# A change to a kernel

A Trainium2 kernel in raw Bass. Each change is traced through the code before it is run; then its result is given, and at the end why.

## The inputs

From the reference program:

~~~python
D_MODEL = 1024
BATCH = 1
SEQ = 128
DEPTH = 2
DEC_BATCH = 1
DEC_SEQ = 256
PAST_LEN = 128
GRID_W = 64
CHUNK = 128
Q_BLOCK = 128
SGU_GROUPS = 4
SGU_WIDTH = 256
MLA_HEADS = 4
MLA_Q_LORA = 256
MLA_KV_LORA = 128
MLA_NOPE = 64
MLA_ROPE = 32
MLA_V = 64
NA_HEADS = 4
NA_HEAD_DIM = 64
NA_WIN_ROWS = 8
NA_WIN_COLS = 16
DIFF_HEADS = 4
DIFF_QK_DIM = 64
DIFF_V_DIM = 2 * DIFF_QK_DIM
N_BRANCHES = 4
PEER_HEADS = 8
PEER_N_KEYS = 128
PEER_N_EXPERTS = PEER_N_KEYS * PEER_N_KEYS
PEER_KEY_DIM = 256
PEER_TOPK = 16
PEER_TOKEN_BLOCK = 128
ROPE_THETA = 10000.0
LN_EPS = 1e-6
NEG_BIG = -1e30
DEEPNORM_ALPHA = (2 * DEPTH) ** 0.25
DEEPNORM_BETA = (8 * DEPTH) ** -0.25
SPLITS = (SGU_WIDTH, SGU_WIDTH,
          MLA_Q_LORA, MLA_KV_LORA, MLA_ROPE,
          NA_HEADS * NA_HEAD_DIM, NA_HEADS * NA_HEAD_DIM, NA_HEADS * NA_HEAD_DIM,
          DIFF_HEADS * 2 * DIFF_QK_DIM, DIFF_HEADS * 2 * DIFF_QK_DIM, DIFF_HEADS * DIFF_V_DIM)
IN_WIDTH = sum(SPLITS)
~~~

The reference program's inputs, by name, type and shape:

~~~text
x_prompt: float32 [1, 128, 1024]
x_sample: float32 [1, 256, 1024]
cache_mla_ckv: float32 [1, 2, 128, 128]
cache_mla_krope: float32 [1, 2, 128, 32]
cache_na_k: float32 [1, 2, 128, 4, 64]
cache_na_v: float32 [1, 2, 128, 4, 64]
cache_diff_k: float32 [1, 2, 128, 4, 128]
cache_diff_v: float32 [1, 2, 128, 4, 128]
c: float32 [1, 1024]
c_ctx: float32 [1024]
w_mod: float32 [2, 1024, 6144]
b_mod: float32 [2, 6144]
w_in: float32 [2, 1024, 3232]
sgu_norm_g: float32 [2, 256]
sgu_w: float32 [2, 4, 128, 128]
sgu_b: float32 [2, 4, 128]
mla_q_norm_g: float32 [2, 256]
mla_w_uq: float32 [2, 256, 384]
mla_kv_norm_g: float32 [2, 128]
mla_w_ukv: float32 [2, 128, 512]
na_rpb: float32 [2, 4, 15, 31]
diff_lambda_q1: float32 [2, 64]
diff_lambda_k1: float32 [2, 64]
diff_lambda_q2: float32 [2, 64]
diff_lambda_k2: float32 [2, 64]
diff_norm_g: float32 [2, 128]
w_branch_a: float32 [2, 256, 1024]
w_branch_b: float32 [2, 256, 1024]
w_branch_c: float32 [2, 256, 1024]
w_branch_d: float32 [2, 512, 1024]
w_gate: float32 [2, 1024, 4096]
b_gate: float32 [2, 4096]
w_out: float32 [2, 1024, 1024]
ln1_g: float32 [2, 1024]
ln1_b: float32 [2, 1024]
peer_w_q: float32 [2, 1024, 2048]
peer_subkeys: float32 [2, 8, 2, 128, 128]
peer_u: float32 [2, 16384, 1024]
peer_v: float32 [2, 16384, 1024]
ln2_g: float32 [2, 1024]
ln2_b: float32 [2, 1024]
~~~

## The kernel

This version passes the check below. Parts that the changes do not touch are left out, as marked.

~~~python
from contextlib import ExitStack
import math
import numpy as np
import concourse.bass as bass
from concourse import mybir
F32 = mybir.dt.float32
I32 = mybir.dt.int32
U32 = mybir.dt.uint32
ALU = mybir.AluOpType
ACT = mybir.ActivationFunctionType
AX = mybir.AxisListType
P = 128
D = 1024
KD = D // P
DEPTH = 2
NT = 3
GRID_W = 64
EPS = 1e-6
ALPHA = (2 * DEPTH) ** 0.25
HEADS = 4
NOPE, ROPE, MV = 64, 32, 64
MQK = NOPE + ROPE
NA_D = 64
DQK, DV = 64, 128
PH, TOPK, NKEYS = 8, 16, 128
NEXP = NKEYS * NKEYS
KSEL = PH * TOPK
NEG_BIG = -1e30
LOWEST = -3.0e38
IN_W = 3232
AU, AV, CQ, CKV, KR, NQ, NK, NV, DQ, DK, DVO = 0, 256, 512, 768, 896, 928, 1184, 1440, 1696, 2208, 2720
C_CKV, C_KR, C_NK, C_NV, C_DK, C_DV, C_W = 0, 128, 160, 416, 672, 1184, 1696
OUT_A, OUT_B, OUT_C, OUT_D = 0, 256, 512, 768
R_SG, R_KVG, R_DG, R_LAM, R_L1G, R_W = 0, 256, 384, 512, 768, 2816
C_BM, C_BG, C_SB, C_QG, C_LI, C_LO, C_L2, COLS = 0, 48, 80, 84, 86, 88, 89, 105
K_ID, K_MA, K_IO, K_C16, K_S16, K_C32, K_S32, K_EPS, K_ON, K_W = 0, 128, 384, 400, 432, 464, 528, 592, 593, 594
W_SLOT = 1024
W_RING = 6
TT_FIRST = [0, 3, 7, 11]
B_NQ, B_NK, B_DQ, B_DK, TT_BLOCKS = 3, 5, 7, 11, 15
TT_SRC = [[CQ, CQ + 128, CKV], [NQ, NQ + 128, NK, NK + 128],
          [DQ + 128 * i for i in range(4)], [DK + 128 * i for i in range(4)]]
TT_CACHE = {0: [(2, C_CKV)], 1: [(2, C_NK), (3, C_NK + 128)], 3: [(i, C_DK + 128 * i) for i in range(4)]}
BRANCH_K = [2, 2, 2, 4]
HEAD_LAG = 2
P_BUFS = 6
SMALL_UQ, SMALL_KV = 0, 1
S_UKV, S_SW = 0, 512
STAGES = [(0, (0,)), (0, (1, 2)), (1, (0,)), (1, (1, 2))]
LATENT, CONTEXT = (1, 3), (0, 2)
EXPERT_TILES = [(0, 0), (0, 1), (0, 2), (1, 0), (1, 1), (1, 2)]
TILE_NO = {lt: n for n, lt in enumerate(EXPERT_TILES)}
TILES = len(EXPERT_TILES)
ALL_EXPERTS = KSEL * TILES
SMALL = 8
TIGHT = (0, 3)
def pair(n):
    return 2 if n in TIGHT else 1
STEP_EXPERTS = [tuple(range(KSEL * n + k, KSEL * n + k + pair(n))) for n in range(TILES) for k in range(0, KSEL, pair(n))]
ALL_STEPS = len(STEP_EXPERTS)
STEP_OF = {e: g for g, es in enumerate(STEP_EXPERTS) for e in es}
FIRST_STEP = [STEP_OF[KSEL * n] for n in range(TILES)] + [ALL_STEPS]
def done_at(tight, packed):
    out = []
    for g, es in enumerate(STEP_EXPERTS):
        n = es[0] // KSEL
        at = g + (tight if n in TIGHT else packed)
        out.append(max(at, out[-1] + (g == FIRST_STEP[n])) if out else at)
    return out
GELU_AT, WTS_AT, DIAG_AT, SUM_AT = done_at(1, 1), done_at(2, 1), done_at(3, 2), done_at(4, 2)
PLACES = SUM_AT[-1] + 1
def steps_at(when):
    out = [[] for _ in range(PLACES)]
    for p, g in enumerate(when):
        out[g].append(p)
    return out
GELU_IN, WTS_IN, DIAG_IN, SUM_IN = steps_at(GELU_AT), steps_at(WTS_AT), steps_at(DIAG_AT), steps_at(SUM_AT)
V_LAG = 6
U_SMALL, V_SMALL = 4, 7
RINGS = U_SMALL + V_SMALL
MORE = 5
PACKED = RINGS // 2 + MORE
MORE_AT = 13184
def row_slots():
    slot, use, before, uses, last = {}, {}, {}, {}, {}
    for n in range(TILES):
        for k in range(KSEL):
            e = KSEL * n + k
            if n in TIGHT:
                takes = [("u", e, k % U_SMALL, (k % U_SMALL,)), ("v", e, U_SMALL + k % V_SMALL, (U_SMALL + k % V_SMALL,))]
            else:
                takes = [("uv", e, RINGS + k % PACKED, (2 * (k % PACKED), 2 * (k % PACKED) + 1))]
            for what, e, at, cells in takes:
                key = (what, e)
                slot[key] = at
                uses[at] = use[key] = uses.get(at, 0) + 1
                before[key] = [x for i, x in enumerate(last.get(c) for c in cells) if x and x not in [last.get(c) for c in cells[:i]]]
                for c in cells:
                    last[c] = key
    return slot, use, before
ROW_SLOT, ROW_USE, ROW_BEFORE = row_slots()
def rows_of_dot(e):
    return ("u" if e // KSEL in TIGHT else "uv", e)
def rows_of_sum(e):
    return ("v" if e // KSEL in TIGHT else "uv", e)
M_BANKS = 6
HEAD_GROUPS = 4
HG = PH // HEAD_GROUPS
TOPK_PIECES = 15
BEST_PIECE = 11
def spread(ap, axis, n):
    shape = list(ap.shape)
    shape[axis] = n
    return ap.broadcast_to(shape)
def heads_of(m):
    return [(i, kind, h) for kind in "BCD" for i in range(len(STAGES[m][1])) for h in range(HEADS)]
def head_step(m, w):
    heads = heads_of(m)
    scores = [("s", m, w, n) for n in range(2 if heads[w][1] == "D" else 1)] if w < len(heads) else []
    pt = [("pt", m, w - HEAD_LAG)] if 0 <= w - HEAD_LAG < len(heads) else []
    o = [("o", m, w - HEAD_LAG - 1)] if w > HEAD_LAG else []
    return scores, pt + o
def branch_items(m, b):
    ot = [("ot", m, b, k) for k in range(BRANCH_K[b])]
    out = []
    for half in range(2):
        gates = [("gate", m, b, 4 * half + n) for n in range(4)]
        products = [("br", m, b, 4 * half + n) for n in range(4)]
        if half == 0:
            out += {0: ot, 3: gates + ot}.get(b, ot + gates) + products
        else:
            out += gates + products
    if b == 3:
        out[len(out) // 2:len(out) // 2] = [("ln1_rows", m)] + [("gb", m, q) for q in range(2)]
    return out
def gates_first(m):
    return [("gate", m, 0, n) for n in range(4)]
def middle_order(m):
    heads = heads_of(m)
    per = len(heads) // 3
    for w in range(len(heads) + HEAD_LAG + 1):
        p = min(w // per, 2)
        i = w - p * per
        scores, rest = head_step(m, w)
        if i == 0:
            wait = HEAD_LAG + 1 if p else 0
            steps = per if p < 2 else per + HEAD_LAG + 1
            late = [x for x in branch_items(m, p) if x not in gates_first(m)]
            share = [[] for _ in range(steps)]
            for n, x in enumerate(late):
                share[wait + n * (steps - wait) // len(late)].append(x)
        yield from scores
        yield from share[i]
        yield from rest
def mod_stage(l):
    return CONTEXT[l]
def modt(l, j):
    return ("modt", mod_stage(l), j, l)
def mod_by_vector(l, j):
    return l == 0 and j >= 4
def mod_items(l, parts):
    out, parts = [], list(parts)
    for n, j in enumerate(parts):
        if mod_by_vector(l, j):
            out += [("macc", mod_stage(l), j, k, l) for k in range(2)] + [modt(l, j)]
        else:
            out += [("mod", mod_stage(l), j, l)] + ([modt(l, parts[n - 1])] if n else [])
    return out if mod_by_vector(l, parts[-1]) else out + [modt(l, parts[-1])]
def stage_items(m):
    l, tiles = STAGES[m]
    T = len(tiles)
    blocks = T + (m in LATENT)
    out = [("begin", m)]
    if m in CONTEXT:
        out += mod_items(l, range(4))
    out += [("hT", m, i, q) for i in range(T) for q in range(2)]
    for j in range(7):
        out += [("proj", m, j, i) for i in range(T)]
        if m in CONTEXT:
            out += ([modt(l, 3 + j)] if j else [])
            if j < 6:
                out += [("macc", m, 4 + j, k, l) for k in range(2)] if mod_by_vector(l, 4 + j) else [("mod", m, 4 + j, l)]
    out += [("norms", m)] + gates_first(m)
    out += [("sgu", m, i) for i in range(T)]
    out += [("tt", m, i, g) for i in range(blocks) for g in range(4) if i < T or g in TT_CACHE]
    out += [("mq", m, i) for i in range(T)]
    out += [("kv", m, b) for b in range(blocks)]
    out += [("mqt", m, i) for i in range(T)]
    out += [("mkt", m, b) for b in range(blocks)]
    out += list(middle_order(m)) + [("outs", m)] + branch_items(m, 3)
    out += [("mix", m, j, i) for j in range(2) for i in range(T)]
    for i in range(T):
        out += [("ln1", m, i)] + [("h2T", m, i, q) for q in range(2)]
    out += [("h2", m, i, q) for i in range(T) for q in range(2)]
    for c in range(16):
        out.append(("pq", m, c))
        if m in CONTEXT and c == 3:
            out += mod_items(l, [10]) + mod_items(l, [11])
    out += [("ps", m, i, q) for i in range(T) for q in range(4)]
    out += [("topk", m, i, g, n) for i in range(T) for g in range(HEAD_GROUPS) for n in range(TOPK_PIECES)]
    return out
def work():
    stages = [stage_items(m) for m in range(len(STAGES))]
    latent = STAGES[1][1]
    def proj(j):
        return [("proj", 1, j, i) for i in range(len(latent))]
    begin = [("begin", 1)] + [("hT", 1, i, q) for i in range(len(latent)) for q in range(2)]
    early = begin + [x for j in range(7) for x in proj(j)] + gates_first(1)
    behind = {("proj", 0, 1, 0): begin, gates_first(0)[-1]: proj(0), ("outs", 0): proj(1), ("ln1", 0, 0): proj(2),
              ("ps", 0, 0, 3): proj(3)}
    first = stages[0].index(("topk", 0, 0, 1, 0))
    out, late = [], stages[0][first:]
    for x in stages[0][:first]:
        out += [x] + behind.get(x, [])
    rest = proj(4) + proj(5) + proj(6) + gates_first(1)
    step = -(-len(late) // len(rest))
    for n, x in enumerate(rest):
        out += [x] + late[step * n:step * (n + 1)]
    out += [x for x in stages[1] if x not in early] + stages[2] + stages[3]
    assert len(out) == len(set(out)) == sum(len(x) for x in stages)
    return out
WORK = work()
PLACE = {x: n for n, x in enumerate(WORK)}
def cost(x):
    T = len(STAGES[x[1]][1])
    return {"mod": 7, "modt": 1, "macc": 6, "hT": 1, "proj": 7, "norms": 12 * T, "gate": 1.8 * T, "sgu": 1, "tt": 1,
            "mq": 2, "kv": 1, "mqt": 1, "mkt": 1, "s": 1.5, "pt": 1, "o": 1, "ot": 1, "br": 0.6 * T, "outs": 8, "gb": 1.5,
            "mix": 7, "ln1": 9, "h2T": 2, "h2": 1, "pq": 1.8 * T, "ps": 1, "topk": 12 / HEAD_GROUPS}.get(x[0], 0)
def deal(first, last, steps):
    total = sum(cost(x) for x in WORK[first:last])
    out, done, n = [], 0.0, first
    for i in range(len(steps)):
        while n < last and done < total * (i + 1) / len(steps):
            done += cost(WORK[n])
            n += 1
        out.append(n)
    return out
def schedule():
    at = [0] * PLACES
    begin = [PLACE[("begin", m)] for m in range(4)] + [len(WORK)]
    spare, start = 24, 4
    for m in CONTEXT:
        n0 = TILE_NO[(STAGES[m][0], 0)]
        lo = FIRST_STEP[n0]
        body = range(lo + (start if m else 0), FIRST_STEP[n0 + 1])
        first = begin[m + 1] if m else PLACE[("topk", m, 0, 1, 3)]
        for n in range(lo, body.start):
            at[n] = begin[m + 1]
        for n, place in zip(body, deal(first, PLACE[("topk", m + 1, 0, 0, 0)], body)):
            at[n] = place
        first, last = PLACE[("topk", m + 1, 0, 1, 2)], begin[min(m + 3, 4)]
        body = range(FIRST_STEP[n0 + 1], FIRST_STEP[n0 + (3 if m == 0 else 2)] - spare)
        for n, place in zip(body, deal(first, last, body)):
            at[n] = place
        for n in range(body.stop, min(FIRST_STEP[n0 + 3] + start, PLACES)):
            at[n] = last
    assert at == sorted(at)
    return at
def finish_items(n):
    return [("fsum", n)] + [("fg", n, q) for q in range(2)] + [("fin", n)] + [("fl", n, q) for q in range(4)]
FINISH_AT = {SUM_AT[FIRST_STEP[n + 1] - 1]: n for n in range(TILES)}
def program():
    at, g, out = schedule(), 0, []
    for place in range(len(WORK) + 1):
        while g < len(at) and at[g] <= place:
            out.append(("step", g))
            if g in FINISH_AT:
                out += finish_items(FINISH_AT[g])
            g += 1
        out += WORK[place:place + 1]
    return out
PROGRAM = program()
LATENT_SHARE = {"proj": (1, 1), "mix": (1, 1), "pq": (1, 1), "gate": (1, 1), "br": (1, 1), "ps": (1, 1), "h2": (1, 1),
                "s": (2, 3), "pt": (2, 3), "o": (2, 3), "ot": (2, 3), "tt": (2, 3), "kv": (2, 3), "mqt": (2, 3), "mkt": (2, 3)}
def vector_sums():
    at, out = schedule(), []
    for e in range(ALL_EXPERTS):
        k, place = e % KSEL, at[SUM_AT[STEP_OF[e]]]
        x = WORK[place] if place < len(WORK) else ("end", -1)
        n, of = LATENT_SHARE.get(x[0], (0, 1)) if x[1] in LATENT else (0, 1) if x[0] in ("topk", "norms", "ln1") else (1, 4)
        out.append(SMALL <= k and (k + 1) * n // of > k * n // of)
    return out
VECTOR_SUM = vector_sums()
def by_vector(e):
    return VECTOR_SUM[e]
SUM_NO, _sums = [], {True: 0, False: 0}
for _e in range(ALL_EXPERTS):
    SUM_NO.append(_sums[by_vector(_e)])
    _sums[by_vector(_e)] += 1
def sums_before(e, vector):
    return sum(by_vector(i) == vector for i in range(e))
XN_NO, _made = {}, 0
for _x in WORK:
    if _x[0] == "begin":
        for _i in range(len(STAGES[_x[1]][1])):
            _made += 1
            XN_NO["hT", _x[1], _i] = _made
    elif _x[0] == "ln1":
        _made += 1
        XN_NO["h2T", _x[1], _x[2]] = _made
EXPERT_WORK = ("step", "fsum", "fg", "fin", "fl")
FIXED_BY = {"proj": "a", "gate": "a", "sgu": "v", "mq": "v", "kv": "a", "mqt": "v", "mkt": "a", "pt": "a", "ot": "a",
            "gb": "a", "o": "v", "br": "v", "mix": "v", "fg": "a", "fl": "v"}
def evacuator(x):
    kind = x[0]
    if kind in ("hT", "h2T", "h2", "ps"):
        return "av"[x[3] % 2]
    if kind == "pq":
        return "av"[x[2] % 2]
    if kind in ("mod", "modt"):
        return "a" if x[3] else "v"
    if kind == "tt":
        return "v" if x[3] == 0 else "a"
    if kind == "s":
        i, what, h = heads_of(x[1])[x[2]]
        return "v" if what == "C" and x[1] in LATENT else "p"
    return FIXED_BY[kind]
NO_PSUM = ("begin", "macc", "norms", "outs", "ln1_rows", "ln1", "topk", "step", "fsum", "fin")
ITEMS = [x for x in PROGRAM if x[0] not in NO_PSUM]
INDEX = {x: n for n, x in enumerate(ITEMS)}
EVAC_BY = [evacuator(x) for x in ITEMS]
EVAC_COUNT = []
_seen = {"v": 0, "a": 0, "p": 0}
for _w in EVAC_BY:
    _seen[_w] += 1
    EVAC_COUNT.append(_seen[_w])
ROWS = [x[1:] for x in WORK if x[0] == "s"]
ROW_NO = {x: n for n, x in enumerate(ROWS)}
LOCAL = {x: n - ROW_NO[(x[0], 0, 0)] for n, x in enumerate(ROWS)}
D_HEADS = [x for x in ROWS if heads_of(x[0])[x[1]][1] == "D" and x[2] == 0]
C_HEADS = [x for x in ROWS if heads_of(x[0])[x[1]][1] == "C" and x[0] in LATENT]
SLOTS = []
for _x in WORK:
    _m = _x[1]
    if _x[0] == "mod":
        SLOTS += [("mod", _m, _x[3], _x[2], q) for q in range(4)]
    elif _x[0] == "macc":
        SLOTS += [("mod", _m, _x[4], _x[2], 2 * _x[3] + q) for q in range(2)]
    elif _x[0] == "proj" and _x[3] == 0:
        SLOTS += [("in", _m, _x[2], q) for q in range(4)]
    elif _x[0] == "sgu" and _x[2] == 0:
        SLOTS += [("small", _m, SMALL_KV), ("small", _m, SMALL_UQ)]
    elif _x[0] == "gate":
        SLOTS += [("gate", _m, _x[2], _x[3])]
    elif _x[0] == "br" and _x[3] % 4 == 0:
        SLOTS += [("branch", _m, _x[2], _x[3] // 4, q) for q in range(BRANCH_K[_x[2]] // 2)]
    elif _x[0] == "mix" and _x[3] == 0:
        SLOTS += [("out", _m, _x[2], q) for q in range(4)]
    elif _x[0] == "pq":
        SLOTS += [("pq", _m, _x[2])]
    elif _x[0] == "ps" and _x[2:] == (0, 0):
        SLOTS += [("sub", _m, q) for q in range(2)]
SLOT_OF = {s: n for n, s in enumerate(SLOTS)}
HEAD_SLOTS = W_RING + RINGS * D // W_SLOT
HEAD_LAST = max(n for n, s in enumerate(SLOTS) if s[1] == 0)
W_PLACE, W_USE, W_BEFORE, _last = [], [], [], {}
for _n, _s in enumerate(SLOTS):
    _p = _n % (HEAD_SLOTS if _n <= HEAD_LAST else W_RING)
    W_PLACE.append(_p)
    W_USE.append(1 + W_PLACE[:-1].count(_p))
    W_BEFORE.append(_last.get(_p))
    _last[_p] = _n
PART_NO, _parts = {}, 0
for _s in SLOTS:
    if _s[0] in ("in", "out") or _s[0] == "mod" and not mod_by_vector(_s[2], _s[3]):
        if _s[-1] < 3:
            _parts += 1
            PART_NO[_s] = _parts
def last_item(s):
    m, T = s[1], len(STAGES[s[1]][1])
    if s[0] == "mod":
        return ("modt" if mod_by_vector(s[2], s[3]) else "mod", m, s[3], s[2])
    if s[0] == "in":
        return ("proj", m, s[2], T - 1)
    if s[0] == "small":
        return ("mq", m, T - 1) if s[2] == SMALL_UQ else ("kv", m, T - 1 + (m in LATENT))
    if s[0] == "gate":
        return s
    if s[0] == "branch":
        of = BRANCH_K[s[2]] // 2
        return ("br", m, s[2], 4 * s[3] + 4 // of * (s[4] + 1) - 1)
    if s[0] == "out":
        return ("mix", m, s[2], T - 1)
    if s[0] == "pq":
        return s
    return ("ps", m, T - 1, 2 * s[2] + 1)
PACK = ([("mod", j, q) for j in range(12) for q in range(4)] + [("in", j, q) for j in range(7) for q in range(4)]
        + [("small", q) for q in range(2)] + [("gate", b, n) for b in range(4) for n in range(8)]
        + [("branch", b, h, q) for b in range(4) for h in range(2) for q in range(BRANCH_K[b] // 2)]
        + [("out", j, q) for j in range(2) for q in range(4)] + [("pq", c) for c in range(16)] + [("sub", q) for q in range(2)])
PACK_OF = {s: n for n, s in enumerate(PACK)}
def slot_width(s):
    if s[0] == "small" and s[2] == SMALL_UQ:
        return 768
    if s[0] == "in":
        return 2 * min(512, IN_W - 512 * s[2])
    return W_SLOT
class Views:
    def __init__(self, work, words, T, base):
        latent = T == 2
        N, blocks = T * P, T + latent
        keys = blocks * P
        at = [base]
        def take(n):
            at[0] += n
            return at[0] - n
        def region(o, n):
            assert o + n <= words
            return work[:, o:o + n]
        self.T, self.N, self.blocks = T, N, blocks
        self.hT = region(take(KD * N), KD * N).rearrange("p (k n) -> p k n", k=KD)
        po = take(T * IN_W)
        self.proj = region(po, T * IN_W).rearrange("p (t n) -> p t n", t=T)
        to = take(TT_BLOCKS * keys)
        self.TT = region(to, TT_BLOCKS * keys).rearrange("p (b n) -> p b n", b=TT_BLOCKS)
        self.hold = region(to + B_DQ * keys, 2048 if latent else 256)
        self.VB = region(take(blocks * 256), blocks * 256).rearrange("p (b n) -> p b n", b=blocks)
        self.MQT = region(take(HEADS * N), HEADS * N).rearrange("p (h n) -> p h n", h=HEADS)
        self.MKT = region(take(HEADS * keys), HEADS * keys).rearrange("p (h n) -> p h n", h=HEADS)
        if latent:
            co = take(C_W)
            self.cache = region(co, C_W)
        mo = take(KD * N)
        self.merged = region(mo, KD * N).rearrange("p (k n) -> p k n", k=KD)
        self.MQ = region(mo, T * 384).rearrange("p (t n) -> p t n", t=T)
        self.KB = region(mo + T * 384, blocks * 384).rearrange("p (b h n) -> p b h n", b=blocks, h=HEADS)
        assert T * 384 + blocks * 384 <= KD * N
        so = take(4 * N)
        self.sg = region(so, 4 * N).rearrange("p (n q) -> p n q", n=4)
        if latent:
            outT = [to, to + 2 * N, to + B_NQ * keys, to + B_DQ * keys]
            assert 4 * N <= 3 * keys
            self.nbs = region(take(768), 768).rearrange("p (r n) -> p r n", r=2)
            self.turn = self.nbs.rearrange("p r n -> p (r n)")
            extra = take(2 * 384)
            self.PB = [self.proj[:, r // 2, DQ + 384 * (r % 2):DQ + 384 * (r % 2) + 384] for r in range(4)]
            self.PB += [region(extra + 384 * r, 384) for r in range(2)]
            self.PT = [region(co + o, 384).rearrange("p (b n) -> p b n", b=3) for o in (0, C_DK)]
            bo = take(2048)
            assert bo >= MORE_AT + 2 * MORE * D and to + T * D <= HEAD_BASE
            self.bias = region(bo, 2048).rearrange("p (t h n) -> p t h n", t=2, h=HEADS)
# ... lines 442 to 467 left out
M_WORDS = 25952
HEAD_BASE = 10560
def build(nc, a, outs):
    with ExitStack() as ctx:
        def sb(name, words, dt=F32):
            return ctx.enter_context(nc.sbuf_tensor(name, [P, words], dt))
        def sem(name):
            return ctx.enter_context(nc.semaphore(name))
# ... lines 476 to 486 left out
        bi = sb("bi", 256, U32)[:, :].rearrange("p (r n) -> p r n", r=2)
        gates = sb("gates", NT * KSEL)
        experts = sb("experts", NT * KSEL, I32)
        h2a = sb("h2a", D)
        acc = sb("acc", D)
# ... lines 492 to 494 left out
        wts = sb("wts", SMALL)
        ring = sb("ring", RINGS * D)
        psum = ctx.enter_context(nc.psum_tensor("psum", [P, 8, 512], F32))
        ident = consts[:, K_ID:K_ID + P]
        ones = consts[:, K_ON:K_ON + 1]
        VIEW = [Views(work, M_WORDS, len(tiles), 0 if m else HEAD_BASE) for m, (_, tiles) in enumerate(STAGES)]
        def pair_of_rows(key):
            c = 2 * (ROW_SLOT[key] - RINGS) * D
            return ring[:, c:c + 2 * D] if c + 2 * D <= RINGS * D else work[:, MORE_AT + c - 2 * (RINGS // 2) * D:MORE_AT + c - 2 * (RINGS // 2) * D + 2 * D]
        def row(what, e):
            if e // KSEL in TIGHT:
                c = ROW_SLOT[(what, e)] * D
                return ring[:, c:c + D]
            both = pair_of_rows(("uv", e))
            return both[:, 0:D] if what == "u" else both[:, D:2 * D]
        def weights(n, width):
            p = W_PLACE[n]
            if p < W_RING:
                return wring[:, p * W_SLOT:p * W_SLOT + width]
            return ring[:, (p - W_RING) * W_SLOT:(p - W_RING) * W_SLOT + width]
        def h2_of(t):
            return h2a[:, :] if t == 0 else VIEW[LATENT[0]].h2[:, t - 1, :]
# ... lines 517 to 529 left out
        best_ready, gate_exp, experts_ready = sem("best_ready"), sem("gate_exp"), sem("experts_ready")
        got = [sem(f"got{i}") for i in range(RINGS + PACKED)]
        dots_ready, gelu_ready, wts_ready, diags_made, rows_added, rows_acc = (
            sem(n) for n in ("dots_ready", "gelu_ready", "wts_ready", "diags_made", "rows_added", "rows_acc"))
        sums_ready, sums_free = sem("sums_ready"), sem("sums_free")
        def bank(name):
            return psum[:, INDEX[name] % M_BANKS, :]
        def full(eng, name):
            eng.wait_ge(psum_full, INDEX[name] + 1)
        def evacuated(eng, name):
            n = INDEX[name]
            eng.wait_ge({"v": dve_evac, "a": act_evac, "p": probs_ready}[EVAC_BY[n]], probs_count(name) if EVAC_BY[n] == "p" else EVAC_COUNT[n])
        def probs_count(name):
            return ROW_NO[name[1:]] + 1
        def all_evacuated(eng, names_):
            for who in "va":
                last = [n for n in names_ if EVAC_BY[INDEX[n]] == who]
                if last:
                    evacuated(eng, max(last, key=lambda n: INDEX[n]))
        def key_blocks(m):
            return list(range(VIEW[m].blocks))
        with nc.Block() as block:
# ... lines 552 to 579 left out
            def _(pe):
                pe.wait_ge(setup_loaded, 16 * 7)
                pe.wait_ge(silu_done, 1)
                def slot(s, k):
                    n = SLOT_OF[s]
                    pe.wait_ge(w_ready[W_PLACE[n]], 16 * W_USE[n])
                    return weights(n, slot_width(s)).rearrange("p (k n) -> p k n", k=k)
                def room(name):
                    if INDEX[name] >= M_BANKS:
                        evacuated(pe, ITEMS[INDEX[name] - M_BANKS])
                    return bank(name)
                def expert_step(g):
                    for e in [e for p in SUM_IN[g] for e in STEP_EXPERTS[p] if not by_vector(e)]:
                        if e % KSEL == 0 and e:
                            pe.wait_ge(sums_free, e // KSEL)
                        pe.wait_ge(got[ROW_SLOT[rows_of_sum(e)]], 16 * ROW_USE[rows_of_sum(e)])
                        pe.wait_ge(diags_made, SUM_NO[e] + 1)
                        for q in range(2):
                            last = nc.tensor.matmul(psum[:, 6 + q, :], wdiag[:, SUM_NO[e] % SMALL, :], row("v", e)[:, 512 * q:512 * (q + 1)],
                                                    start=(e % KSEL == 0), stop=False)
                        last.then_inc(rows_added, 1)
                def expert_work(it):
# ... lines 602 to 604 left out
                    elif kind == "fsum":
                        pe.wait_ge(rows_acc, sums_before(KSEL * (n + 1), True))
                        for q in range(2):
                            last = nc.tensor.matmul(psum[:, 6 + q, :], ident, acc[:, 512 * q:512 * (q + 1)], start=False, stop=True)
# ... lines 609 to 620 left out
                for it in PROGRAM:
# ... lines 622 to 627 left out
                    T, N = v.T, v.N
# ... lines 629 to 856 left out
            def _(act):
                act.wait_ge(setup_loaded, 16 * 7)
                nc.scalar.activation(silu, silu, ACT.Silu).then_inc(silu_done, 1)
                def taken(ins):
                    return ins.then_inc(act_evac, 1)
                sq, psq = [0], [0]
                def square_roots(width, scale):
                    sq[0] += 1
                    act.wait_ge(sq_in, sq[0])
                    nc.scalar.activation(stat[:, 16:16 + width], stat[:, 0:width], ACT.Sqrt,
                                         bias=consts[:, K_EPS:K_EPS + 1], scale=scale).then_inc(sq_out, 1)
                def expert_step(g):
                    for p in GELU_IN[g]:
                        es = STEP_EXPERTS[p]
                        act.wait_ge(dots_ready, es[-1] + 1)
                        s = es[0] % SMALL
                        nc.scalar.activation(acts[:, s:s + len(es)], dots[:, s:s + len(es)], ACT.Gelu).then_inc(gelu_ready, 1)
                    for p in DIAG_IN[g]:
                        act.wait_ge(wts_ready, p + 1)
                        for e in STEP_EXPERTS[p]:
                            if by_vector(e):
                                continue
# ... lines 879 to 897 left out
                def shift_scale(it, sh, sc):
                    kind, m, i, q = it
                    l, tiles = STAGES[m]
                    c = min(tiles[0], 1)
                    full(act, it)
                    evacuated(act, modt(l, 3 if kind == "hT" else 9))
                    for k in range(4):
                        n = 4 * q + k
                        last = nc.scalar.activation(VIEW[m].hT[:, n, i * P:(i + 1) * P], bank(it)[:, k * P:(k + 1) * P], ACT.Identity,
                                                    bias=modT[l][:, sh + n, c:c + 1], scale=modT[l][:, sc + n, c:c + 1])
                    taken(last)
                for it in PROGRAM:
# ... lines 910 to 915 left out
                    T, N = v.T, v.N
# ... lines 917 to 1037 left out
                    elif kind == "topk" and it[4] == BEST_PIECE:
                        t = tiles[it[2]]
                        act.wait_ge(best_ready, HEAD_GROUPS * TILE_NO[(l, t)] + it[3] + 1)
                        gt = gates[:, t * KSEL + it[3] * HG * TOPK:t * KSEL + (it[3] + 1) * HG * TOPK]
                        nc.scalar.activation(gt, gt, ACT.Exp).then_inc(gate_exp, 1)
            @block.vector
            def _(dve):
                dve.wait_ge(setup_loaded, 16 * 7)
                steps = [0]
                def step(ins):
                    steps[0] += 1
                    ins.then_inc(dve_step, 1)
                def sync():
                    dve.wait_ge(dve_step, steps[0])
                def link(ins):
                    step(ins)
                    sync()
                def taken(ins):
                    return ins.then_inc(dve_evac, 1)
                sq, psq = [0], [0]
                def roots(width):
                    sync()
                    sq[0] += 1
                    dve.sem_inc(sq_in, 1)
                    dve.wait_ge(sq_out, sq[0])
                    link(nc.vector.reciprocal(stat[:, 32:32 + width], stat[:, 16:16 + width]))
                bn = stat[:, 160:256]
                def mean_var(slot_, src, width):
                    nb = (width + 511) // 512
                    part = bn[:, 12 * (slot_ % 3):12 * (slot_ % 3) + 6 * nb]
                    for i in range(nb):
                        step(nc.vector.bn_stats(part[:, 6 * i:6 * i + 6], src[:, i * (width // nb):(i + 1) * (width // nb)]))
                    sync()
                    link(nc.vector.bn_aggr(bn[:, 36 + 2 * slot_:38 + 2 * slot_], part))
                    step(nc.vector.tensor_copy(stat[:, slot_:slot_ + 1], bn[:, 37 + 2 * slot_:38 + 2 * slot_]))
                def expert_step(g):
                    for e in [e for p in SUM_IN[g] for e in STEP_EXPERTS[p] if by_vector(e)]:
                        add_row(e)
                    if g < ALL_STEPS:
                        n = STEP_EXPERTS[g][0] // KSEL
                        l, t = EXPERT_TILES[n]
                        if g == FIRST_STEP[n]:
                            m = [n_ for n_, (l_, ts) in enumerate(STAGES) if l_ == l and t in ts][0]
                            evacuated(dve, ("h2", m, STAGES[m][1].index(t), 0))
                            evacuated(dve, ("h2", m, STAGES[m][1].index(t), 1))
                        for e in STEP_EXPERTS[g]:
                            u, key = row("u", e), rows_of_dot(e)
                            dve.wait_ge(got[ROW_SLOT[key]], 16 * ROW_USE[key])
                            nc.vector.tensor_tensor_reduce(u, u, h2_of(t), 1.0, 0.0, ALU.mult, ALU.add,
                                                           dots[:, e % SMALL:e % SMALL + 1]).then_inc(dots_ready, 1)
                    for p in WTS_IN[g]:
                        e, size = STEP_EXPERTS[p][0], len(STEP_EXPERTS[p])
                        s, tk = e % SMALL, EXPERT_TILES[e // KSEL][1] * KSEL + e % KSEL
                        dve.wait_ge(gelu_ready, p + 1)
                        if e >= SMALL:
# ... lines 1093 to 1096 left out
                def add_row(e):
                    n, w, v_row = e // KSEL, wts[:, e % SMALL:e % SMALL + 1], row("v", e)
                    dve.wait_ge(wts_ready, STEP_OF[e] + 1)
                    dve.wait_ge(got[ROW_SLOT[rows_of_sum(e)]], 16 * ROW_USE[rows_of_sum(e)])
                    if SUM_NO[e] == sums_before(KSEL * n, True):
                        if n:
                            dve.wait_ge(sums_ready, n)
                        ins = nc.vector.tensor_scalar(acc[:, :], v_row, w, None, ALU.mult)
                    else:
                        dve.wait_ge(rows_acc, SUM_NO[e])
                        ins = nc.vector.scalar_tensor_tensor(out=acc[:, :], in0=v_row, scalar=w, in1=acc[:, :], op0=ALU.mult, op1=ALU.add)
                    ins.then_inc(rows_acc, 1)
# ... lines 1109 to 1148 left out
                def normalised(m, i, k):
                    nc.vector.tensor_scalar(VIEW[m].xn[:, i, :], x[:, STAGES[m][1][i], :], bn[:, 36 + 2 * k:37 + 2 * k], stat[:, 32 + k:33 + k],
                                            ALU.subtract, ALU.mult).then_inc(xn_ready, 1)
                def shift_scale(it, sh, sc):
                    kind, m, i, q = it
                    l, tiles = STAGES[m]
                    c = min(tiles[0], 1)
                    full(dve, it)
                    evacuated(dve, modt(l, 3 if kind == "hT" else 9))
                    for k in range(4):
                        n = 4 + k
                        last = nc.vector.tensor_scalar(VIEW[m].hT[:, n, i * P:(i + 1) * P], bank(it)[:, k * P:(k + 1) * P],
                                                       modT[l][:, sc + n, c:c + 1], modT[l][:, sh + n, c:c + 1], ALU.mult, ALU.add)
                    taken(last)
# ... lines 1163 to 1183 left out
                def rotate(dst, src, t, groups, half, kc, ks, hold):
                    cs = spread(consts[:, kc + (t - 1) * half:kc + t * half].unsqueeze(1), 1, groups)
                    sn = spread(consts[:, ks + (t - 1) * half:ks + t * half].unsqueeze(1), 1, groups)
                    x1, x2 = src[:, :, 0:half], src[:, :, half:2 * half]
                    bufs = [hold[:, i * groups * half:(i + 1) * groups * half].rearrange("p (g n) -> p g n", g=groups) for i in range(4)]
                    for b_, (u, w) in zip(bufs, [(x1, cs), (x2, sn), (x2, cs), (x1, sn)]):
                        step(nc.vector.tensor_tensor(b_, u, w, ALU.mult))
                    sync()
                    step(nc.vector.tensor_tensor(dst[:, :, 0:half], bufs[0], bufs[1], ALU.subtract))
                    return nc.vector.tensor_tensor(dst[:, :, half:2 * half], bufs[2], bufs[3], ALU.add)
                def norms(m):
                    v, (l, tiles) = VIEW[m], STAGES[m]
                    T = v.T
# ... lines 1197 to 1244 left out
                def ln1(m, i):
                    v, (l, tiles) = VIEW[m], STAGES[m]
                    xt = x[:, tiles[i], :]
                    if i == 0:
                        dve.wait_ge(ln1_in, 16 * (m + 1))
                    mean_var(0, xt, D)
                    roots(1)
                    link(nc.vector.scalar_tensor_tensor(out=xt, in0=xt, scalar=bn[:, 36:37], in1=v.ln1[:, 0:D], op0=ALU.subtract, op1=ALU.mult))
                    link(nc.vector.scalar_tensor_tensor(out=xt, in0=xt, scalar=stat[:, 32:33], in1=v.ln1[:, D:2 * D], op0=ALU.mult, op1=ALU.add))
                    mean_var(0, xt, D)
                    roots(1)
                    normalised(m, i, 0)
# ... lines 1257 to 1276 left out
                def top_experts(m, i, g):
# ... lines 1278 to 1297 left out
                    yield
                    gt = gates[:, t * KSEL + n0:t * KSEL + n0 + HG * TOPK].rearrange("p (h k) -> p h k", h=HG)
                    bg = best[:, h0:h0 + HG, :]
                    nc.vector.tensor_tensor(gt, bg, spread(bg[:, :, 0:1], 2, TOPK), ALU.subtract).then_inc(best_ready, 1)
# ... lines 1302 to 1318 left out
                    link(nc.vector.tensor_scalar(selA, selA, cols[:, l, C_LO:C_LO + 1], None, ALU.add))
                    nc.vector.tensor_copy(experts[:, t * KSEL + n0:t * KSEL + n0 + HG * TOPK], selA).then_inc(experts_ready, 1)
                    dve.wait_ge(gate_exp, HEAD_GROUPS * TILE_NO[(l, t)] + g + 1)
                    link(nc.vector.tensor_reduce(stat[:, 0:HG], gt, AX.X, ALU.add))
# ... lines 1323 to 1333 left out
                for it in PROGRAM:
# ... lines 1335 to 1340 left out
                    T, N = v.T, v.N
# ... lines 1342 to 1512 left out
            def _(pool):
                pool.wait_ge(setup_loaded, 16 * 7)
                def ask(what, e):
                    key = (what, e)
                    for was, b in ROW_BEFORE[key]:
                        if was == "u":
                            pool.wait_ge(dots_ready, b + 1)
                        else:
                            pool.wait_ge(rows_acc if by_vector(b) else rows_added, SUM_NO[b] + 1)
                    at = EXPERT_TILES[e // KSEL][1] * KSEL + e % KSEL
                    index = bass.IndirectOffsetOnAxis(ap=experts[:, at:at + 1], axis=0)
                    if what == "uv":
                        dst, table = pair_of_rows(key), a["peer_uv"]
                    else:
                        dst, table = row(what, e), a["peer_" + what]
                    pool.indirect_dma_start(dst, None, table, index).then_inc(got[ROW_SLOT[key]], 16)
                for n in range(TILES):
                    for k in range(KSEL):
                        e = KSEL * n + k
                        if k % (HG * TOPK) == 0:
                            pool.wait_ge(experts_ready, e // (HG * TOPK) + 1)
                        if n not in TIGHT:
                            ask("uv", e)
                            continue
                        ask("u", e)
                        if k >= V_LAG:
                            ask("v", e - V_LAG)
                    if n in TIGHT:
                        for e in range(KSEL * (n + 1) - V_LAG, KSEL * (n + 1)):
                            ask("v", e)
_OUTS = [(1, 128, 1024), (1, 256, 1024), (2, 128, 128), (2, 128, 32), (2, 128, 256), (2, 128, 256), (2, 128, 512), (2, 128, 512)]
_SHAPES = [(1, 128, 1024), (1, 256, 1024), (1, 2, 128, 128), (1, 2, 128, 32), (1, 2, 128, 4, 64), (1, 2, 128, 4, 64),
           (1, 2, 128, 4, 128), (1, 2, 128, 4, 128)]
def shape_constants():
# ... lines 1547 to 1552 left out
    c[:, K_MA:K_MA + 256] = np.tile(np.where(inside, 0.0, NEG_BIG), (2, 4))
# ... lines 1554 to 1567 left out
    def put(key, block):
        pack[:, PACK_OF[key], :, 0:block.shape[-1]] = block
    def rows_of(w, col, width, k0, nk):
        block = w[:, k0 * P:(k0 + nk) * P, col:col + width].reshape(DEPTH, nk, P, width)
        return block.transpose(0, 2, 1, 3).reshape(DEPTH, P, nk * width)
# ... lines 1573 to 1617 left out
def kernel(**inputs):
    import concourse.bacc as _bacc
    from concourse.bass_utils import run_bass_kernel_spmd as _run
    nc = _bacc.Bacc("TRN2", target_bir_lowering=False, num_devices=1)
    arrays = {f"in_{n}": w for n, w in layouts({k: np.asarray(w) for k, w in inputs.items()}).items()}
    a = {n[3:]: nc.dram_tensor(n, w.shape, F32, kind="ExternalInput").ap() for n, w in arrays.items()}
    outs = [nc.dram_tensor(f"out_{i}", s, F32, kind="ExternalOutput").ap() for i, s in enumerate(_OUTS)]
    build(nc, a, outs)
    r = _run(nc, [arrays], core_ids=[0])
    return tuple(r.results[0][f"out_{i}"].reshape(s) for i, s in enumerate(_SHAPES))
~~~

## The check

Each version is built for the chip and then run in the instruction-level simulator with its race detector on. The run must end, and the outputs must be finite and agree with the reference within bounds. A version can fail by a data race, a semaphore race, a deadlock, NaN or inf, wrong values, a read of memory that it has not written, or a refusal by the build. The simulator fills memory that was never written with NaN and refuses most reads of bytes that still belong to an earlier tile.

## Change 1, to the kernel above

~~~diff
--- before.py
+++ after.py
@@ -54,9 +54,8 @@
 ALL_EXPERTS = KSEL * TILES
 SMALL = 8
 TIGHT = (0, 3)
-def pair(n):
-    return 2 if n in TIGHT else 1
-STEP_EXPERTS = [tuple(range(KSEL * n + k, KSEL * n + k + pair(n))) for n in range(TILES) for k in range(0, KSEL, pair(n))]
+PAIR = 2
+STEP_EXPERTS = [tuple(range(e, e + PAIR)) for e in range(0, ALL_EXPERTS, PAIR)]
 ALL_STEPS = len(STEP_EXPERTS)
 STEP_OF = {e: g for g, es in enumerate(STEP_EXPERTS) for e in es}
 FIRST_STEP = [STEP_OF[KSEL * n] for n in range(TILES)] + [ALL_STEPS]
@@ -238,7 +237,7 @@
 def schedule():
     at = [0] * PLACES
     begin = [PLACE[("begin", m)] for m in range(4)] + [len(WORK)]
-    spare, start = 24, 4
+    spare, start = 12, 4
     for m in CONTEXT:
         n0 = TILE_NO[(STAGES[m][0], 0)]
         lo = FIRST_STEP[n0]
~~~

### Trace

1. The hunks.
 - Hunk 1 drops `pair(n)` and makes every step two experts. `STEP_EXPERTS`, `STEP_OF`, `FIRST_STEP`, all four `*_AT` tables and `PLACES` change. The row slots, which depend only on n and k, do not. The slots touched include `dots`, `acts`, `wts`; the counters include `gelu_ready` and `wts_ready` (per step) and `dots_ready`, `diags_made`, `rows_added`, `rows_acc` (per expert).
 - Hunk 2 sets `spare` from 24 to 12 in `schedule()`, which moves steps in program order and, through `vector_sums()`, the engine of some sums.

2. New sizes. Each tile has 64 steps: `FIRST_STEP` = 0, 64, 128, 192, 256, 320, 384. The last sum is at 383 + 2 = 385, so `PLACES` = 386. Before, tiles 1, 2, 4 and 5 had 128 steps each.

3. Does `schedule()` still hold its assert? For m=0 the bodies are 0..63 and 64..179, then 180..195 get `begin[3]`. For m=2, 192..195 get `begin[3]`, the bodies are 196..255 and 256..307, then 308..385 get `len(WORK)`. Every index is filled and the places rise. The last sum of tile 2 is at 191 + 2 = 193, still below 196. `assert at == sorted(at)` holds.

4. Do eight `dots` and `wts` slots suffice for pairs in a packed tile? Step g writes the `dots` slots of step g-4. On the vector queue, the weights of step g-4 at place g-3 waited `gelu_ready` for that step, before the dots at place g. The `dots` reuse closes on `dve.wait_ge(gelu_ready, p + 1)`. The wait for `wts` reuse is under `if e >= SMALL:` in left-out lines.

5. Does the ten-slot packed ring suffice in the steady state? Dots of step g need expert 2g+1, whose slot held 2g-9, of step g-5. Its sum is at place g-3, ahead of place g. The middle of a packed tile runs.

6. Boundary of tile 0 to tile 1, by `done_at`. `WTS_AT` = `done_at(2, 1)`: step 62 at 64, step 63 at 65, step 64 at max(65, 66) = 66. `DIAG_AT`: step 63 at 66. `SUM_AT`: step 63 at 67, step 64 at max(66, 68) = 68.

7. Which cells do the first packed rows take? `(2 * (k % PACKED), 2 * (k % PACKED) + 1)`: expert 128 takes cells 0,1; 129 takes 2,3; 130 takes 4,5. Cells 0..3 last held u rows of 124..127, freed by `dots_ready`. Cell 4 is `U_SMALL + k % V_SMALL` with k%7 = 0; the last such k is 126. Cell 5 belongs last to 127. So `ROW_BEFORE[("uv", 130)]` = v of 126 and v of 127.

8. Who waits for whom at expert 130? The pool, before asking for it, executes `pool.wait_ge(rows_acc if by_vector(b) else rows_added, SUM_NO[b] + 1)` for b = 126 and 127. These sums need weights of step 63: on the vector engine `dve.wait_ge(wts_ready, STEP_OF[e] + 1)` = 64; on the tensor engine `pe.wait_ge(diags_made, SUM_NO[e] + 1)`, with the diagonal made after `act.wait_ge(wts_ready, p + 1)` = 64. Either way `wts_ready` must reach 64.

9. Can `wts_ready` reach 64 in time? In the vector `expert_step(65)` the order is: sums of step 61; then `for e in STEP_EXPERTS[g]`, which is now (130, 131), with `dve.wait_ge(got[ROW_SLOT[key]], 16 * ROW_USE[key])`; and only then `for p in WTS_IN[g]`, which is where step 63 stands. The vector queue therefore stops on `got` of expert 130 before producing the weights of step 63. The pool gives expert 130 only after the sums of 126 and 127, which need these weights. This is a closed cycle.

10. Did the old code have the same cycle? There step 64 is (128), 65 is (129), 66 is (130). Weights of step 63 come at place 65, after the dots of 129 only (cells 2,3, freed by dots). Dots of 130 come at place 66, so `wts_ready` = 64 already stands and the tensor engine can sum. That needs 126 and 127 not to be vector sums, consistent with place 67 falling among `topk` items, share (0, 1). Two experts per packed step pull the need one place ahead of the supply.

11. Could left-out lines break the cycle? Lines 1093 to 1096 lie inside the `WTS_IN` loop, after the blocked wait, so no unseen wait there helps. The tail of the scalar `expert_step` still begins with the wait on `wts_ready`. Tile 3 to tile 4 has the same shape, but is not reached.

12. Weighing. The schedule's assert and the steady state hold. The first fault met is the cycle at place 65: vector on `got` of 130, pool on the sums of 126 and 127, these on step 63's weights, queued behind the vector's wait. It depends on no timing. The forecast is a deadlock.

Verdict before the run: it deadlocks (chance of passing: 3 in 100).

### Result

The version deadlocked.

~~~text
DeadlockException: Deadlock detected!
simulate(): machine quiescent with 18 timeline(s) still parked — deadlock:
  Core 0: ACT waits for DVE, DVE waits for PL, PL waits for PE, PE waits for ACT.
  Core 0: ACT is stuck at I-9782 (Activation, kernel.py:872): dots_ready (Sem172) is 130 and must be >= 132. DVE I-25938 (ISA, kernel.py:1085) would add 1, but comes 1 instruction after I-15404, where DVE is stuck; 637 more instructions would add to it.
  Core 0: DVE is stuck at I-15404 (CustomDveAnt, kernel.py:1085): got13 (Sem164) is 0 and must be >= 16. PL I-22510 (DMACopy, kernel.py:1527) would add 16, but comes 2 instructions after I-22507, where PL is stuck; 51 more instructions would add to it.
  Core 0: PL is stuck 
~~~

## Trying a fix

Step 9 found it: got13 (0, needs 16) is expert 130 and stops DVE at place 65. ACT's dots_ready 130, needing 132, is the Gelu of step 65, queued at place 66 ahead of step 63's diagonal; weights and diagonal must come a place earlier. The PL line is cut.

~~~diff
--- before.py
+++ after.py
@@ -67,5 +67,5 @@
         out.append(max(at, out[-1] + (g == FIRST_STEP[n])) if out else at)
     return out
-GELU_AT, WTS_AT, DIAG_AT, SUM_AT = done_at(1, 1), done_at(2, 1), done_at(3, 2), done_at(4, 2)
+GELU_AT, WTS_AT, DIAG_AT, SUM_AT = done_at(1, 1), done_at(1, 1), done_at(2, 2), done_at(4, 2)
 PLACES = SUM_AT[-1] + 1
 def steps_at(when):
~~~

Step 63's weights move to place 64, behind dots that need only freed u rows, and its diagonal to place 65, before the Gelu of step 65. The tensor engine, with only topk items between, can sum 126 and 127 at place 67. Tile 3 to 4 is mended alike. Sum places and engines stay. The risk is a left-out wait or gate normalisation that counted on the later tight weights; the slot arithmetic leaves room. Chance of passing: 82 in 100.

The patched version passed the check.

The run confirms that the moved tables end the deadlock, and that neither tight-to-packed boundary stops the patched version; the patched version was not run on a chip. The patch cures the fault and keeps paired steps. It gives up the place between Gelu and weights in the tight tiles. "weights and diagonal must come a place earlier" holds only while expert 130's cells and the order inside `expert_step` stay. The two moves were not tested apart.

## Why change 1 failed

The rule: whatever frees a row slot must stand, on every in-order queue of its chain, before any wait for the row that reuses it or for work done on that row. It comes from code and message. Before the change, one expert per packed step kept it. The Trainium skill's page on PSUM calls the scalar, vector and GpSimd queues strict FIFO and says that matmuls start in program order, so a chip would likely hang too (not run).

The trace in hindsight. The forecast of the deadlock was right, and steps 7 to 9 decided it.

Step 11 looked only at the scalar wait on `wts_ready`. The message shows that engine stopped earlier, at a Gelu, so a second edge leads back to the vector engine. Step 10's view that 126 and 127 are not vector sums was an estimate; the pool waiting for the tensor engine supports it. Step 4 left the `wts` reuse wait open, in left-out lines; the patched version passed, which shows no conflict there but does not show what the wait is. The failing run did not reach the boundary of tiles 3 and 4; the patched version did and passed it.

To carry over. When a change puts more items into one step of a software pipeline, check the first steps after a change of buffer layout: each item's slot must be freed by work that stands earlier on every in-order queue of the chain than any wait for that item or for a result made from it.
